# A change to a kernel

A Trainium2 kernel in Tile for eight cores. Each change is traced through the code before it is run; then its result is given, and at the end why.

## The inputs

From the reference program:

~~~python
D_MODEL = 1024
BATCH = 1
SEQ = 512
DEPTH = 1
PLE_DIM = 256
D_MIX = D_MODEL
HEAD_DIM = 64
RMS_EPS = 1e-6
CONV_W = D_MIX // 4
CONV_K = 3
NSA_HEADS = 6
NSA_KV_HEADS = 2
NSA_GROUP = NSA_HEADS // NSA_KV_HEADS
NSA_W = NSA_HEADS * HEAD_DIM
NSA_KV_W = NSA_KV_HEADS * HEAD_DIM
CMP_BLOCK = 32
CMP_STRIDE = 16
SLC_BLOCK = 64
SLC_TOPK = 16
WIN = 512
Q_BLOCK = 128
FORCE_SCORE = 1e4
DIL_PAIRS = ((128, 1), (512, 4), (2048, 16))
DIL_HEADS_PER_PAIR = 2
DIL_HEADS = DIL_HEADS_PER_PAIR * len(DIL_PAIRS)
DIL_W = DIL_HEADS * HEAD_DIM
DIL_BLOCK = 128
IN_SIZES = ((CONV_W,) * 4
            + (NSA_W,) + (NSA_KV_W,) * 6
            + (NSA_HEADS * 3, NSA_W)
            + (DIL_W,) * 4)
D_IN = sum(IN_SIZES)
kernel_name = "hymba_conv_nsa_dilated_hybrid"
_drawn_inputs = setup_float32
def setup_float32(seed: int = 0) -> dict:
    key = jax.random.key(0)
    ks = jax.random.split(key, 13)
    f32 = jnp.float32
    x = jax.random.normal(ks[0], (BATCH, SEQ, D_MODEL), f32)
    p = jax.random.normal(ks[1], (DEPTH, BATCH, SEQ, PLE_DIM), f32)
    norm_mix = 1.0 + 0.05 * jax.random.normal(ks[2], (DEPTH, D_MODEL), f32)
    w_in = jax.random.normal(ks[3], (DEPTH, D_MODEL, D_IN), f32) * D_MODEL ** -0.5
    conv_w = jax.random.normal(ks[4], (DEPTH, CONV_K, CONV_W), f32) * CONV_K ** -0.5
    conv_b = 0.02 * jax.random.normal(ks[5], (DEPTH, CONV_W), f32)
    cmp_pe = 0.5 * jax.random.normal(ks[6], (DEPTH, 2, CMP_BLOCK, HEAD_DIM), f32)
    cmp_w1 = jax.random.normal(ks[7], (DEPTH, 2, CMP_BLOCK * HEAD_DIM, HEAD_DIM), f32) * (CMP_BLOCK * HEAD_DIM) ** -0.5
    cmp_w2 = jax.random.normal(ks[8], (DEPTH, 2, HEAD_DIM, HEAD_DIM), f32) * HEAD_DIM ** -0.5
    w_out = jax.random.normal(ks[9], (DEPTH, D_MIX, D_MODEL), f32) * D_MIX ** -0.5
    w_ple_gate = jax.random.normal(ks[10], (DEPTH, D_MODEL, D_MODEL), f32) * D_MODEL ** -0.5
    w_ple_proj = jax.random.normal(ks[11], (DEPTH, PLE_DIM, D_MODEL), f32) * PLE_DIM ** -0.5
    norm_final = 1.0 + 0.05 * jax.random.normal(ks[12], (D_MODEL,), f32)
    return {"x": x, "p": p, "norm_mix": norm_mix, "w_in": w_in, "conv_w": conv_w,
            "conv_b": conv_b, "cmp_pe": cmp_pe, "cmp_w1": cmp_w1, "cmp_w2": cmp_w2,
            "w_out": w_out, "w_ple_gate": w_ple_gate, "w_ple_proj": w_ple_proj,
            "norm_final": norm_final}
def setup_float32(seed=0):
    import zlib
    import numpy as np
    out = dict(_drawn_inputs(seed))
    spreads = {}
    factors = {'conv_b': 8.0}
    for name, (base, spread) in spreads.items():
        noise = np.random.default_rng([zlib.crc32(name.encode()), seed]).standard_normal(out[name].shape)
        drawn = base * np.exp(spread * noise) if base else spread * noise
        out[name] = __import__('jax').numpy.asarray(drawn.astype(out[name].dtype))
    for name, factor in factors.items():
        out[name] = (out[name] * factor).astype(out[name].dtype)
    return out
def setup_inputs():
    return {k: jnp.asarray(v).astype(jnp.bfloat16) for k, v in setup_float32(0).items()}
~~~

## The kernel

This version passes the check below. Parts that the changes do not touch are left out, as marked.

~~~python
import ml_dtypes
import numpy as np
from concourse import mybir, bass
from concourse.libnrt import ArmIdentity
from concourse.kernels.custom_comms.operand import get_peer_info
BF = mybir.dt.bfloat16
F32 = mybir.dt.float32
I32 = mybir.dt.int32
AF = mybir.ActivationFunctionType
OP = mybir.AluOpType
AX = mybir.AxisListType
ET = mybir.EngineType
NEG = -1.0e30
ENGS = {ET.PE, ET.Activation, ET.DVE, ET.Pool}
EPS = 1e-6
GRP = [list(range(8))]
C_AB, C_AC, C_AH, C_AZ = 0, 256, 512, 768
C_NQ, C_KC, C_VC = 1024, 1408, 1536
C_KV = 1664
C_G, C_NZ = 2176, 2194
C_DQ, C_DK, C_DV, C_DZ = 2578, 2962, 3346, 3730
def input_shard_spec():
    return {"p": (None, None, ("core_a", "core_b", "hbm"), None)}
class Ctx:
    pass
def bc_mid(ap, n):
    return ap.unsqueeze(1).to_broadcast([ap.shape[0], n] + list(ap.shape[1:]))
def bc_last(ap, n):
    return ap.unsqueeze(len(ap.shape)).to_broadcast(list(ap.shape) + [n])
def silu_rows(c, pool, ps, rs, out, rows=slice(0, 128), nm="z"):
    nc = c.nc
    zh = pool.tile([128, 512], F32, name="zh", tag="zh", bufs=2)
    th = pool.tile([128, 512], F32, name="th", tag="th", bufs=2)
    nc.vector.scalar_tensor_tensor(zh[rows], ps, 0.5, rs, op0=OP.mult, op1=OP.mult)
    nc.scalar.activation(th[rows], zh[rows], AF.Tanh)
    if len(out.shape) == 3:
        v = lambda t: t[rows].rearrange("p (s t) -> p s t", s=8)
        nc.vector.scalar_tensor_tensor(out, v(th), 1.0, v(zh), op0=OP.add, op1=OP.mult)
    else:
        nc.vector.scalar_tensor_tensor(out, th[rows], 1.0, zh[rows], op0=OP.add, op1=OP.mult)
def proj_fm(c, psum, w, c0, m):
    nc = c.nc
    ps = psum.tile([128, 512], F32, name="pp", tag="pp", bufs=4)
    for k in range(8):
        nc.tensor.matmul(ps[0:m], lhsT=w[:, k, c0:c0 + m], rhs=c.xgv[:, k, :], start=(k == 0), stop=(k == 7))
    return ps
def warm(c, psum, n, tag="T"):
    if n:
        wu = psum.tile([128, 256], F32, name="wu", tag=tag, bufs=2)
        for i in range(n):
            c.nc.tensor.matmul(wu[:], lhsT=c.ones[:], rhs=c.ones2[:], start=True, stop=True)
def prep(c, psum, pool, krows, w):
    nc = c.nc
    if krows is not None:
        c.ksc = pool.tile([128, 1], F32, name="ksc")
        nc.vector.memset(c.ksc[:], 1.0)
        nc.vector.memset(c.ksc[krows], 0.125)
    gp = psum.tile([128, 16], BF, name="gp", tag="T", bufs=2)
    nc.tensor.transpose(gp[:], c.gr[:], c.ident[0:16, 0:16])
    nc.vector.tensor_copy(c.g16[:], gp[:, 0:8])
    ss = psum.tile([128, 512], F32, name="ss", tag="pp", bufs=4)
    pp = psum.tile([128, 512], F32, name="pp", tag="pp", bufs=4)
    def xg(t0, t1):
        sl = slice(8 * t0, 8 * t1)
        nc.vector.tensor_tensor(c.xg[:, sl].rearrange("p (t k) -> p t k", k=8), c.xT[:, sl].rearrange("p (t k) -> p t k", k=8),
                                bc_mid(c.g16[:], t1 - t0), op=OP.mult)
    def sumsq(t0, t1):
        for k in range(8):
            nc.tensor.matmul(ss[:, t0:t1], lhsT=c.ones[:], rhs=c.sqv[:, k, t0:t1], start=(k == 0), stop=(k == 7))
    def proj(t0, t1):
        for k in range(8):
            nc.tensor.matmul(pp[:, t0:t1], lhsT=w[:, k, :], rhs=c.xgv[:, k, t0:t1], start=(k == 0), stop=(k == 7))
# ... lines 73 to 83 left out
    c.rs = pool.tile([128, 512], F32, name="rs")
    ln = pool.tile([128, 512], F32, name="ln")
    nc.scalar.activation(ln[:], ss[:], AF.Ln, scale=1.0 / 1024.0, bias=c.eps[:])
    nc.scalar.activation(c.rs[:], ln[:], AF.Exp, scale=-0.5)
    nc.scalar.preload_act_table_set("exp_and_others")
    return pp
def prep_pool(c, pool, part=None):
    nc = c.nc
    if part in (None, 0):
        rsb = pool.tile([1, 512], BF, name="rsb")
        nc.gpsimd.tensor_copy(rsb[:], c.rs[0:1])
        c.rsb = rsb
        for n in range(8):
            nc.gpsimd.tensor_scalar(c.gfd[:, n], c.ident[:], c.gf32[:, n:n + 1], None, op0=OP.mult)
        nc.gpsimd.memset(c.F_in[:], 0.0)
    if part in (None, 1):
        nc.gpsimd.tensor_copy(c.xown[:], c.xTv[:, :, 64 * c.S:64 * c.S + 64])
def send(c, i):
    src, dst = ((c.K_out, c.K_in), (c.Z_out, c.Z_in), (c.E_out, c.E_in))[i]
    src = c.xT[:, 0:2048].rearrange("p (s f) -> p s f", s=8) if i == 1 and c.S < 6 else src[:]
    pat = {"rearrange": "R p S f -> S p R f"} if i else {"repeat": "R p f -> S p R f"}
    c.inc = getattr(c, "inc", {})
    c.inc[i] = c.cc.remote_dma_broadcast_einops(dst[:], src, remote_sem=c.cc.sems[i], **pat)
def recv(c, i):
    c.cc.wait_inc(c.cc.sems[i], c.inc[i], acquire=[(c.K_in, c.Z_in, c.E_in)[i][:]])
def rstd_tok(c, psum, pool, perms):
    nc = c.nc
    n = len(perms)
    pt = psum.tile([128, 16], F32, name="rt", tag="O", bufs=2)
    for i, sl in enumerate(perms):
        nc.tensor.matmul(pt[:, i:i + 1], lhsT=c.rsb[0:1, sl], rhs=c.ones[0:1, 0:1], start=True, stop=True)
    rsT = pool.tile([128, n], F32, name="rsT")
    nc.vector.tensor_copy(rsT[:], pt[:, 0:n])
    return rsT
def s2_prefetch(c, part, eng=None):
    dma = (eng or c.nc.sync).dma_start
    wo = c.ins["w_out"][0]
    wg = c.ins["w_ple_gate"][0].rearrange("(k p) n -> p k n", p=128)
    if part == 0:
        dma(out=c.pr[:], in_=c.ins["p"][0, 0])
        dma(out=c.wp[:], in_=c.ins["w_ple_proj"][0].rearrange("(k p) n -> p k n", p=128))
    elif part == 1:
        dma(out=c.wo[:, 6:8, :], in_=wo[0:256, :].rearrange("(j r) n -> r j n", j=2))
        dma(out=c.wo[0:64, 3:5, :], in_=wo[640:768, :].rearrange("(j r) n -> r j n", j=2))
        dma(out=c.wo[64:128, 3:5, :], in_=wo[768:896, :].rearrange("(j r) n -> r j n", j=2))
        dma(out=c.wo[:, 5, :], in_=wo[896:1024, :])
    elif part == 2:
        dma(out=c.wo[:, 0:3, :], in_=wo[256:640, :].rearrange("(j r) n -> r j n", j=3))
        for q in range(3):
            dma(out=c.wg[:, 2 * q:2 * q + 2, :], in_=wg[:, 2 * q:2 * q + 2, :])
    if part == 3:
        dma(out=c.wg[:, 6:8, :], in_=wg[:, 6:8, :])
def s2_pre_a(c, psum):
    nc = c.nc
    ptp = psum.tile([128, 128], BF, name="ptp", tag="O", bufs=2)
    for k in range(2):
        nc.tensor.transpose(ptp[:, 64 * k:64 * k + 64], c.pr[:, 128 * k:128 * k + 128], c.ident[0:64, 0:64])
    nc.scalar.copy(c.pT[:], ptp[:].rearrange("p (k t) -> p k t", k=2))
def s2_pre_b(c, psum):
    nc = c.nc
    ppp = psum.tile([128, 8, 64], F32, name="ppp", tag="pp", bufs=4)
    for n in range(8):
        for k in range(2):
            nc.tensor.matmul(ppp[:, n], lhsT=c.wp[:, k, 128 * n:128 * n + 128], rhs=c.pT[:, k], start=(k == 0), stop=(k == 1))
    return lambda: nc.scalar.activation(c.pph[:], ppp[:], AF.Copy, scale=0.5)
def s2_pre(c, psum):
    s2_pre_a(c, psum)
    s2_pre_b(c, psum)()
def role_A(c, S):
# ... lines 153 to 155 left out
    with tc.sbuf_pool(name="a%d" % S, bufs=1) as pool, tc.psum_pool(name="aps%d" % S, bufs=1) as psum:
        w2 = pool.tile([128, 8, 128], BF, name="wA2")
        w3 = pool.tile([128, 8, 128], BF, name="wA3")
        wv = pool.tile([128, 8, 73], BF, name="wAv")
# ... lines 160 to 173 left out
        with tc.manual_schedule(engines=ENGS):
            send(c, 0)
            cmask = pool.tile([128, 2, 32], BF, name="cmask")
# ... lines 177 to 193 left out
            kq = pool.tile([128, 512], BF, name="kq")
# ... lines 195 to 199 left out
            q01 = pool.tile([128, 512], BF, name="q01")
            nc.vector.tensor_tensor(q01[:], p3[:], rs[:], op=OP.mult)
            V = c.zt[:, 2048:2816].rearrange("p (i e) -> p i e", i=4)
            gt = pool.tile([128, 4, 9], F32, name="gt")
# ... lines 204 to 207 left out
            den = pool.tile([128, 4, 3], F32, name="den")
            def stage_S(i):
                for _ in S_steps(i):
                    pass
            def S_steps(i):
                n = 128 * (i + 1)
                P = {}
                for h in (2, 0, 1):
                    qt, kt = hq[h]
                    tag = "T" if i == 2 and h < 2 else "pp"
                    sp = psum.tile([128, 512], F32, name="S", tag=tag, bufs=2 if tag == "T" else 4)
# ... lines 219 to 221 left out
                    nm = pool.tile([128, 1], F32, name="nm", tag="nm", bufs=6)
# ... lines 223 to 226 left out
                    pr = pool.tile([128, 512], BF, name="pr", tag="pr", bufs=12)
                    nc.scalar.activation(pr[:, 0:n], sp[:, 0:n], AF.Exp, bias=nm[:], accum_out=den[:, i, h:h + 1])
                    P[h] = pr
            def stage_N(i):
                n = 128 * (i + 1)
                sc = pool.tile([128, 3], F32, name="sc", tag="sc", bufs=4)
                nc.vector.reciprocal(sc[:], den[:, i])
                nc.vector.tensor_tensor(sc[:], sc[:], gt[:, i].rearrange("p (h b) -> p h b", b=3)[:, :, 1 + b], op=OP.mult)
                Ps = []
                for h in range(3):
                    ps_ = pool.tile([128, 512], BF, name="ps", tag="ps", bufs=12)
                    nc.vector.tensor_scalar(ps_[:, 0:n], st[i][h][:, 0:n], sc[:, h:h + 1], None, op0=OP.mult)
                    Ps.append(ps_)
                st[i] = Ps
            def stage_T(i):
                n = 128 * (i + 1)
                out = []
                for h in range(3):
                    tp = psum.tile([128, 512], BF, name="T", tag="T" if h < 2 else "pp", bufs=2 if h < 2 else 4)
                    for _ in range((0, 4, 0, 5)[i] if h == 0 else 0):
                        nc.tensor.transpose(tp[:, 0:128], c.ident[:], c.ident[:])
                    for j in range(i + 1):
                        nc.tensor.transpose(tp[:, 128 * j:128 * j + 128], st[i][h][:, 128 * j:128 * j + 128], c.ident[:])
                    pt = pool.tile([128, 512], BF, name="pt", tag="pt", bufs=12)
                    (nc.vector.tensor_copy if h == 0 else nc.scalar.copy)(pt[:, 0:n], tp[:, 0:n])
                    out.append(pt)
                st[i] = out
            def stage_O(i):
                tag = "O" if b == 0 or i in own else "pp"
                o = psum.tile([128, 256], F32, name="O", tag=tag, bufs=2 if tag == "O" else 4)
                st["o%d" % i] = o
                for h in range(3):
                    for j in range(i + 1):
                        nc.tensor.matmul(Odst(o, h), lhsT=V[:, j, Vc(h)], rhs=st[i][h][:, 128 * j:128 * j + 128],
                                         start=(j == 0 and h < 2), stop=(j == i and i not in own), skip_group_check=True)
                if i not in own:
                    O_out(i)
            def Odst(o, h):
                return o[64 * h:64 * h + 64, 0:128] if h < 2 else o[:, 128:256]
            def Vc(h):
                return slice(64, 128) if h < 2 else slice(64, 192) if g == 0 else slice(0, 128)
            def stage_Ocmp(i):
                for h in range(3):
                    nc.tensor.matmul(Odst(st["o%d" % i], h), lhsT=vz[0:96, h, Vc(h)], rhs=st["pcT"][0:96, (i - 2 * b) * 128:(i - 2 * b) * 128 + 128],
                                     start=False, stop=True, skip_group_check=True)
                O_out(i)
            def O_out(i):
                o = st["o%d" % i]
                (nc.scalar.copy if i % 2 == 0 else nc.vector.tensor_copy)(
                    c.E_out[:, 2 * i:2 * i + 2].rearrange("p s (m t) -> p m s t", m=2), o[:].rearrange("p (m s t) -> p m s t", m=2, s=2))
            SC = pool.tile([128, 2, 3, 32], F32, name="SC")
            SCf = SC[:].rearrange("p i h n -> p (i h) n")
            def cmp_S():
                sa = psum.tile([128, 2, 3, 32], F32, name="sa", tag="pp", bufs=4)
                nc.tensor.matmul(sa[:], lhsT=c.ident[:], rhs=cmask[:].unsqueeze(2).to_broadcast([128, 2, 3, 32]), start=True, stop=False, skip_group_check=True)
                for h, (qt, kt) in enumerate(((q01, kc0), (q01, kc1), (kq, kc1))):
                    for ib in range(2):
                        i = 2 * b + ib
                        nc.tensor.matmul(sa[:, ib, h], lhsT=qt[:, 128 * i:128 * i + 128], rhs=kt, start=False,
                                         stop=True, skip_group_check=True)
                saf = sa[:].rearrange("p i h n -> p (i h) n")
                mx = pool.tile([128, 6], F32, name="cmx")
                nc.vector.tensor_reduce(mx[:], saf, axis=AX.X, op=OP.max)
                nc.vector.tensor_tensor(SCf, saf, bc_last(mx[:], 32), op=OP.subtract)
                st["PC"] = PC = pool.tile([128, 6, 32], F32, name="PC")
                nc.scalar.activation(PC[:], SCf, AF.Exp)
            def cmp_N():
                PC = st["PC"]
                dn = pool.tile([128, 6], F32, name="cdn")
                st["PCb"] = PCb = pool.tile([128, 6, 32], BF, name="PCb")
                nc.vector.tensor_reduce(dn[:], PC[:], axis=AX.X, op=OP.add)
                yield
                nc.vector.reciprocal(dn[:], dn[:])
                yield
                nc.vector.tensor_tensor(dn[:].rearrange("p (i h) -> p i h", h=3), dn[:].rearrange("p (i h) -> p i h", h=3),
                                        gt[:, 2 * b:2 * b + 2].rearrange("p i (h b) -> p i h b", b=3)[:, :, :, 0], op=OP.mult)
                yield
                nc.vector.tensor_tensor(PCb[:], PC[:], bc_last(dn[:], 32), op=OP.mult)
                yield
            def cmp_T():
                PCb = st["PCb"]
                tpc = psum.tile([128, 256], BF, name="tpc", tag="pp", bufs=4)
                for _ in range(3):
                    nc.tensor.transpose(tpc[:, 0:128], c.ident[:], c.ident[:])
                for ib in range(2):
                    nc.tensor.transpose(tpc[0:96, 128 * ib:128 * ib + 128], PCb[:, 3 * ib:3 * ib + 3].rearrange("p h n -> p (h n)"), c.ident[:])
                pcT = pool.tile([96, 256], BF, name="pcT")
                nc.scalar.copy(pcT[:], tpc[0:96])
                st["pcT"] = pcT
            def stage_V():
                rsT = rstd_tok(c, psum, pool, [slice(128 * i, 128 * i + 128) for i in range(4)])
                pv = psum.tile([128, 4, 73], F32, name="pv", tag="O", bufs=2)
                for i in range(4):
                    for k in range(8):
                        nc.tensor.matmul(pv[:, i], lhsT=c.xgv[:, k, 128 * i:128 * i + 128], rhs=wv[:, k, :],
                                         start=(k == 0), stop=(k == 7))
                nc.vector.tensor_tensor(gt[:], pv[:, :, 64:73], bc_last(rsT[:], 9), op=OP.mult)
                nc.vector.tensor_tensor(V[:, :, 64:128], pv[:, :, 0:64], bc_last(rsT[:], 64), op=OP.mult)
                nc.scalar.activation(gt[:], gt[:], AF.Tanh, scale=0.5)
            stage_S(3)
            S2 = S_steps(2)
            next(S2)
            stage_V()
            for _ in S2:
                pass
            nc.vector.tensor_scalar(gt[:], gt[:], 0.5, 0.5, op0=OP.mult, op1=OP.add)
            stage_N(3)
            stage_S(1)
# ... lines 335 to 342 left out
            stage_N(0)
            pph_out = s2_pre_b(c, psum)
            cN = cmp_N()
            next(cN)
            stage_T(1)
            pph_out()
            next(cN)
            next(cN)
            next(cN)
            stage_O(3)
            stage_T(0)
            cmp_T()
            stage_O(2)
            stage_O(1)
            stage_O(0)
            stage_Ocmp(own[1])
            stage_Ocmp(own[0])
            warm(c, psum, 2)
def role_C(c, S):
    j = S - 4
    nc, tc, ins = c.nc, c.tc, c.ins
    win = ins["w_in"][0].rearrange("(k p) n -> p k n", p=128)
    def hc(base, p):
        o = base + 64 * (2 * p + j)
        return win[:, :, o:o + 64]
    with tc.sbuf_pool(name="c%d" % S, bufs=1) as pool, tc.psum_pool(name="cps%d" % S, bufs=1) as psum:
        wqk = [pool.tile([128, 8, 128], BF, name="wqk%d" % p) for p in range(3)]
        wv = pool.tile([128, 8, 192], BF, name="wv")
# ... lines 371 to 376 left out
        mB = pool.tile([128, 1152], BF, name="mB")
        m4 = mB[:, 1024:1152]
        mBv = mB[:, 0:1024].rearrange("p (c n) -> p c n", c=4)
        wz = pool.tile([128, 8, 128], BF, name="wz")
# ... lines 381 to 390 left out
        with tc.manual_schedule(engines=ENGS):
# ... lines 392 to 402 left out
            nm = pool.tile([128, 3, 4], F32, name="cnm")
            den = pool.tile([128, 3, 4], F32, name="cden")
            P0 = pool.tile([128, 4, 256], BF, name="P0")
            P12 = pool.tile([128, 2, 4, 128], BF, name="P12")
            def qk_evac(pi, ps):
                q, k = qk[pi]
                nc.vector.tensor_tensor(perm(q[0:64]), nat(ps[0:64]), nat(rs[0:64]), op=OP.mult)
                nc.vector.scalar_tensor_tensor(perm(k[0:64]), nat(ps[64:128]), 0.125, nat(rs[64:128]), op0=OP.mult, op1=OP.mult)
            def S12(pi):
                q, k = qk[pi]
                mm = c.tri[:] if pi == 1 else m4
                sp = psum.tile([128, 4, 128], F32, name="S12", tag="pp", bufs=4)
                for cc in range(4):
                    cs = slice(128 * cc, 128 * cc + 128)
                    nc.tensor.matmul(sp[:, cc], lhsT=q[:, cs], rhs=k[:, cs], start=True, stop=False)
                    nc.tensor.matmul(sp[:, cc], lhsT=c.ident[:], rhs=mm, start=False, stop=True)
                nc.vector.tensor_reduce(nm[:, pi], sp[:], axis=AX.X, op=OP.max, negate=True)
                for cc in range(4):
                    nc.scalar.activation(P12[:, pi - 1, cc], sp[:, cc], AF.Exp, bias=nm[:, pi, cc:cc + 1], accum_out=den[:, pi, cc:cc + 1])
            for ag in range(4):
                src = p0[0:64, 128 * ag:128 * ag + 128].rearrange("p (a c) -> p c a", c=4)
                r_ = rs[0:64, 128 * ag:128 * ag + 128].rearrange("p (a c) -> p c a", c=4)
                nc.vector.tensor_tensor(zq[0:64, :, ag, 32 * ag:32 * ag + 32], src, r_, op=OP.mult)
            nc.vector.scalar_tensor_tensor(k0[0:64], p0[64:128], 0.125, rs[64:128], op0=OP.mult, op1=OP.mult)
            p1 = proj_fm(c, psum, wqk[1], 0, 128)
            qk_evac(1, p1)
            for cc in range(4):
                sp = psum.tile([128, 256], F32, name="S0", tag="pp", bufs=4)
                nc.tensor.matmul(sp[:], lhsT=c.ident[:], rhs=mBv[:, cc], start=True, stop=False)
                nc.tensor.matmul(sp[:, 128:256], lhsT=zq[:, cc, 0], rhs=k0[:, 0:128], start=False, stop=False)
                for ag in range(1, 4):
# ... lines 434 to 436 left out
            S12(1)
            p2 = proj_fm(c, psum, wqk[2], 0, 128)
            qk_evac(2, p2)
            pz = proj_fm(c, psum, wz, 0, 128)
            szA = pool.tile([128, 512], BF, name="szA")
            silu_rows(c, pool, pz[:], rs[:], szA[:])
            S12(2)
            sl = [slice(128 * i, 128 * i + 128) for i in range(4)] + [bass.DynSlice(i, 128, step=4) for i in range(4)]
            M = pool.tile([128, 4], F32, name="cM")
            nc.vector.tensor_tensor(M[:], nm[:, 0], nm[:, 1], op=OP.min)
            nc.vector.tensor_tensor(M[:], M[:], nm[:, 2], op=OP.min)
            e = pool.tile([128, 3, 4], F32, name="ce")
            nc.vector.tensor_tensor(e[:], bc_mid(M[:], 3), nm[:], op=OP.subtract)
            nc.scalar.activation(e[:], e[:], AF.Exp)
            rsT = rstd_tok(c, psum, pool, sl)
            s2_pre_a(c, psum)
            pvb = psum.tile([128, 4, 128], F32, name="pvb", tag="pp", bufs=4)
            for i in range(4):
                for k in range(8):
                    nc.tensor.matmul(pvb[:, i], lhsT=c.xgv[:, k, bass.DynSlice(i, 128, step=4)], rhs=wv[:, k, 64:192], start=(k == 0), stop=(k == 7))
            pva = psum.tile([128, 4, 64], F32, name="pva", tag="pp", bufs=4)
            for i in range(4):
                for k in range(8):
                    nc.tensor.matmul(pva[:, i], lhsT=c.xgv[:, k, 128 * i:128 * i + 128], rhs=wv[:, k, 0:64], start=(k == 0), stop=(k == 7))
            warm(c, psum, 4)
            V12 = pool.tile([128, 4, 128], BF, name="V12")
            nc.vector.tensor_tensor(V12[:], pvb[:], bc_last(rsT[:, 4:8], 128), op=OP.mult)
            nc.vector.tensor_tensor(den[:], den[:], e[:], op=OP.mult)
            tot = pool.tile([128, 4], F32, name="ctot")
            nc.vector.tensor_reduce(tot[:], den[:].rearrange("p a b -> p b a"), axis=AX.X, op=OP.add)
            nc.vector.reciprocal(tot[:], tot[:])
            nc.vector.tensor_tensor(e[:], e[:], bc_mid(tot[:], 3), op=OP.mult)
            Q0 = pool.tile([128, 4, 256], BF, name="Q0")
            Q12 = pool.tile([128, 2, 4, 128], BF, name="Q12")
            for cc in range(4):
                nc.vector.tensor_scalar(Q12[:, 0, cc], P12[:, 0, cc], e[:, 1, cc:cc + 1], None, op0=OP.mult)
                nc.scalar.activation(Q12[:, 1, cc], P12[:, 1, cc], AF.Copy, scale=e[:, 2, cc:cc + 1])
            for cc in range(4):
                nc.vector.tensor_scalar(Q0[:, cc], P0[:, cc], e[:, 0, cc:cc + 1], None, op0=OP.mult)
            PT0 = pool.tile([128, 2, 4, 128], BF, name="PT0")
            PT12 = pool.tile([128, 2, 512], BF, name="PT12")
            def tr12(pi):
                tp = psum.tile([128, 512], BF, name="T", tag="T", bufs=2)
                for cc in range(4):
                    nc.tensor.transpose(tp[:, 128 * cc:128 * cc + 128], Q12[:, pi, cc], c.ident[:])
                (nc.scalar.copy if pi else nc.vector.tensor_copy)(PT12[:, pi], tp[:])
            def tr0(s):
                tp = psum.tile([128, 512], BF, name="T0", tag="pp", bufs=4)
                for cc in range(4):
                    nc.tensor.transpose(tp[:, 128 * cc:128 * cc + 128], Q0[:, cc, 128 * s:128 * s + 128], c.ident[:])
                (nc.vector.tensor_copy if s else nc.scalar.copy)(PT0[:, s], tp[:].rearrange("p (c a) -> p c a", c=4))
            tr12(0)
            tr12(1)
            tr0(1)
            tr0(0)
            V0 = pool.tile([128, 4, 64], BF, name="V0")
            nc.vector.tensor_tensor(V0[:], pva[:], bc_last(rsT[:, 0:4], 64), op=OP.mult)
            R3 = slice(64 * j, 64 * j + 64)
            o01 = psum.tile([128, 512], F32, name="o01", tag="O", bufs=2)
            o2 = psum.tile([128, 512], F32, name="o2", tag="O", bufs=2)
# ... lines 497 to 516 left out
def role_V(c, S):
    nc, tc, ins = c.nc, c.tc, c.ins
    win = ins["w_in"][0].rearrange("(k p) n -> p k n", p=128)
    with tc.sbuf_pool(name="d%d" % S, bufs=1) as pool, tc.psum_pool(name="dps%d" % S, bufs=1) as psum:
        W = {}
        for nm_, eng, base in (("ac", nc.scalar, C_AC), ("ah", nc.scalar, C_AH), ("az", nc.sync, C_AZ), ("ab", nc.sync, C_AB)):
            W[nm_] = pool.tile([128, 8, 256], BF, name="w" + nm_)
            eng.dma_start(out=W[nm_][:], in_=win[:, :, base:base + 256])
        cvr = pool.tile([4, 256], BF, name="cvr")
        nc.sync.dma_start(out=cvr[0:3], in_=ins["conv_w"][0])
        nc.sync.dma_start(out=cvr[3:4], in_=ins["conv_b"][:, :])
        s2_prefetch(c, 0)
        s2_prefetch(c, 1)
        s2_prefetch(c, 2)
        s2_prefetch(c, 3)
        zo = c.Z_out[:].rearrange("p s (m t) -> p s m t", m=4)
        v3 = lambda t: t[:].rearrange("p (s t) -> p s t", s=8)
        with tc.manual_schedule(engines=ENGS):
            send(c, 0)
            us = [pool.tile([128, 514], BF, name="u%d" % j) for j in range(2)]
            for u in us:
                nc.gpsimd.memset(u[:, 0:2], 0.0)
            def mul(ps, nm_):
                t = pool.tile([128, 512], BF, name=nm_, tag=nm_, bufs=2)
                nc.vector.tensor_tensor(t[:], ps[:], c.rs[:], op=OP.mult)
                return t
            pac = prep(c, psum, pool, None, W["ac"][:, :, 0:128])
            rs = c.rs
            ac = mul(pac, "ac")
            cv = pool.tile([128, 2, 4], F32, name="cv")
            cvd = pool.tile([128, 2, 3, 128], BF, name="cvd")
            szs = []
            ys = []
            for j in range(2):
                pah = proj_fm(c, psum, W["ah"], 128 * j, 128)
                if j == 0:
                    for jj in range(2):
                        pcv = psum.tile([128, 4], BF, name="pcv", tag="T", bufs=2)
                        nc.tensor.transpose(pcv[:], cvr[:, 128 * jj:128 * jj + 128], c.ident[0:4, 0:4])
                        nc.vector.tensor_copy(cv[:, jj], pcv[:])
                        for i in range(3):
                            nc.gpsimd.tensor_scalar(cvd[:, jj, i], c.ident[:], cv[:, jj, i:i + 1], None, op0=OP.mult)
                    prep_pool(c, pool)
                    nc.gpsimd.memset(c.E_out[:], 0.0)
                    nc.gpsimd.memset(zo[:, :, 2:4], 0.0)
                    recv(c, 0)
                ah = mul(pah, "ah")
                nc.vector.tensor_tensor(us[j][:, 2:514], ac[:], ah[:], op=OP.mult)
                if j == 0:
                    pac = proj_fm(c, psum, W["ac"], 128, 128)
                    ac = mul(pac, "ac")
            for j in range(2):
                paz = proj_fm(c, psum, W["az"], 128 * j, 128)
                sz = pool.tile([128, 512], F32, name="sz%d" % j)
                silu_rows(c, pool, paz[:], rs[:], sz[:])
                py = psum.tile([128, 512], F32, name="py", tag="O", bufs=2)
                for i in range(3):
                    nc.tensor.matmul(py[:], lhsT=cvd[:, j, i], rhs=us[j][:, i:i + 512], start=(i == 0), stop=(i == 2))
                y = pool.tile([128, 512], BF, name="y%d" % j)
                nc.vector.scalar_tensor_tensor(y[:], py[:], cv[:, j, 3:4], sz[:], op0=OP.add, op1=OP.mult)
                ys.append(y)
            for j in range(2):
                pab = proj_fm(c, psum, W["ab"], 128 * j, 128)
                ab = mul(pab, "ab")
                nc.vector.tensor_tensor(zo[:, :, j], v3(ab), v3(ys[j]), op=OP.mult)
            s2_pre(c, psum)
def role_K(c, S):
    nc, tc, ins = c.nc, c.tc, c.ins
    win = ins["w_in"][0].rearrange("(k p) n -> p k n", p=128)
    with tc.sbuf_pool(name="d%d" % S, bufs=1) as pool, tc.psum_pool(name="dps%d" % S, bufs=1) as psum:
        wk = pool.tile([128, 8, 256], BF, name="wk")
        wz = pool.tile([128, 8, 512], BF, name="wz")
        cw1 = pool.tile([128, 32, 64], BF, name="cw1")
        pen = pool.tile([32, 2, 64], BF, name="pen")
        cw2 = pool.tile([128, 128], BF, name="cw2")
        for g in range(2):
            for v in range(2):
                o, b_ = 128 * g + 64 * v, C_KC + 128 * v + 64 * g
                (nc.sync if g and v else nc.scalar).dma_start(out=wk[:, :, o:o + 64], in_=win[:, :, b_:b_ + 64])
        for kv in range(2):
            nc.sync.dma_start(out=cw1[64 * kv:64 * kv + 64], in_=ins["cmp_w1"][0, kv].rearrange("(l e) o -> e l o", e=64))
# ... lines 598 to 602 left out
        nc.sync.dma_start(out=wz[:, :, 384:512], in_=win[:, :, C_DZ + 256:C_DZ + 384])
        s2_prefetch(c, 0)
        s2_prefetch(c, 1)
        zo = c.Z_out[:].rearrange("p s (m t) -> p s m t", m=4)
        with tc.manual_schedule(engines=ENGS):
            hk = c.zt[0:64, 1024:1088].rearrange("p (g n) -> p g n", g=2)
            hv = c.zt[:, 1088:1152].rearrange("p (g n) -> p g n", g=2)
            KC = pool.tile([128, 16, 2, 34], BF, name="KC")
            for g in range(2):
                if g == 0:
                    p1 = prep(c, psum, pool, None, wk[:, :, 0:128])
                    rs = c.rs
                else:
                    p1 = psum.tile([128, 512], F32, name="pp", tag="pp", bufs=4)
                    for k in range(8):
                        nc.tensor.matmul(p1[:], lhsT=wk[:, k, 128 * g:128 * g + 128], rhs=c.xgv[:, k, :], start=(k == 0), stop=(k == 7))
                    pe = psum.tile([128, 32], BF, name="peT", tag="T", bufs=2)
                    nc.tensor.transpose(pe[:], pen[:].rearrange("l v e -> l (v e)"), c.ident[0:32, 0:32])
                    nc.scalar.copy(KC[:, :, :, 0], bc_last(pe[:, 0:16], 2))
                    nc.scalar.copy(KC[:, :, :, 33], bc_last(pe[:, 16:32], 2))
                nc.vector.tensor_tensor(KC[:, :, g, 1:33], p1[:].rearrange("p (n j) -> p j n", j=16),
                                        rs[:].rearrange("p (n j) -> p j n", j=16), op=OP.mult)
            pcs = []
            for kv in range(2):
                r = slice(64 * kv, 64 * kv + 64)
                pc = psum.tile([128, 2, 64], F32, name="pc%d" % kv, tag="O", bufs=2)
                for l in range(32):
                    if l < 16:
                        nc.tensor.matmul(pc[r, :, 0:32], lhsT=cw1[r, l], rhs=KC[r, l, :, 0:32], start=(l == 0), stop=False, skip_group_check=True)
                    else:
                        nc.tensor.matmul(pc[r, :, 1:33], lhsT=cw1[r, l], rhs=KC[r, l - 16, :, 2:34], start=False, stop=(l == 31), skip_group_check=True)
                pcs.append(pc)
            pz = proj_fm(c, psum, wz, 0, 128)
            zc = pool.tile([128, 2, 31], F32, name="czc")
            tcn = pool.tile([128, 2, 31], F32, name="ctn")
            for kv in range(2):
                r, pc = slice(64 * kv, 64 * kv + 64), pcs[kv]
                nc.vector.tensor_scalar(zc[r], pc[r, :, 1:32], pc[r, 0, 0:1], pc[r, 0, 32:33], op0=OP.add, op1=OP.add)
            nc.scalar.activation(tcn[:], zc[:], AF.Tanh, scale=0.5)
            nc.vector.scalar_tensor_tensor(hk[:, :, 0:31], tcn[0:64], 1.0, zc[0:64], op0=OP.add, op1=OP.mult)
            nc.vector.scalar_tensor_tensor(hv[64:128, :, 0:31], tcn[64:128], 1.0, zc[64:128], op0=OP.add, op1=OP.mult)
            pk = psum.tile([128, 64], F32, name="pk", tag="O", bufs=2)
            nc.tensor.matmul(pk[:], lhsT=cw2[0:64], rhs=hk.rearrange("p g n -> p (g n)"), start=True, stop=True)
            pvc = psum.tile([128, 64], F32, name="pvc", tag="O", bufs=2)
            nc.tensor.matmul(pvc[0:64], lhsT=hv[64:128].rearrange("p g n -> p (g n)"), rhs=cw2[64:128, 0:64], start=True, stop=True)
            nc.vector.tensor_scalar(c.K_out[:, 0:64], pk[:], 0.0625, None, op0=OP.mult)
            nc.scalar.activation(c.K_out[0:64, 64:128], pvc[0:64], AF.Copy, scale=0.5)
            send(c, 0)
            gate = pool.tile([1, 64], BF, name="gate")
            nc.sync.dma_start(out=gate[:], in_=c.K_out[0:1, 0:64])
            s2_prefetch(c, 2)
            s2_prefetch(c, 3)
            prep_pool(c, pool)
            nc.gpsimd.memset(c.E_out[:], 0.0)
            recv(c, 0)
            silu_rows(c, pool, pz[:], rs[:], zo[:, :, 0])
            for m in range(1, 4):
                pz = proj_fm(c, psum, wz, 128 * m, 128)
                silu_rows(c, pool, pz[:], rs[:], zo[:, :, m])
            s2_pre(c, psum)
def s2(c, S):
    nc, tc = c.nc, c.tc
    with tc.psum_pool(name="ps2%d" % S, bufs=1) as ps2, tc.sbuf_pool(name="s2%d" % S, bufs=1) as sp, \
            tc.manual_schedule(engines={ET.PE, ET.Activation, ET.DVE}):
        phs = [ps2.tile([128, 4, 64], F32, name="ph%d" % hf) for hf in range(2)]
        for n in range(8):
            nc.tensor.matmul(phs[n // 4][:, n % 4], lhsT=c.ident[:], rhs=c.xown[:, n], start=(n % 4 == 0), stop=False, skip_group_check=True)
        Zv = c.Z_in[:].rearrange("p r (m t) -> p r m t", m=4)
        pt3 = [ps2.tile([128, 2, 128], F32, name="pt3%d" % i) for i in range(2)]
        def wo_mm(hf, ks, last=False):
            for k, y in ks:
                for n in range(4 * hf, 4 * hf + 4):
                    nc.tensor.matmul(phs[hf][:, n - 4 * hf], lhsT=c.wo[:, k, 128 * n:128 * n + 128], rhs=y, start=False,
                                     stop=(last and k == ks[-1][0]), skip_group_check=True)
        def dummy(n):
            for _ in range(n):
                nc.tensor.matmul(pt3[0][:], lhsT=c.ones[:], rhs=c.ones2[:], start=True, stop=True)
        send(c, 1)
        recv(c, 1)
        send(c, 2)
        recv(c, 2)
        early = [(6, Zv[:, 6, 0]), (7, Zv[:, 6, 1])]
        dummy(4 if S < 6 else 10 if S == 6 else 15)
        wo_mm(0, early)
        wo_mm(1, early)
        dummy(0 if S < 6 else 3)
        Ev = c.E_in[:].rearrange("p r (m t) -> p r m t", m=2)
        t0 = sp.tile([128, 2, 2, 64], BF, name="t0")
        h02 = sp.tile([128, 2, 64], BF, name="h02")
        h15 = sp.tile([128, 2, 64], BF, name="h15")
        nc.vector.tensor_tensor(t0[:], Ev[:, 0:4:2, 0:2], Ev[:, 1:4:2, 0:2], op=OP.add)
        nc.vector.tensor_tensor(h02[:], t0[:, :, 0], Zv[:, 7, 0:3:2], op=OP.mult)
        for i in range(2):
            r = slice(64 * i, 64 * i + 64)
            nc.vector.tensor_tensor(h15[r, 0], t0[r, i, 1], Zv[r, 7, 1], op=OP.mult)
        for i in range(2):
            r = slice(64 * i, 64 * i + 64)
# ... lines 700 to 706 left out
        h2b = sp.tile([128, 8, 64], BF, name="h2b")
        nc.scalar.copy(h2b[:, 0:4], phs[0][:])
        nc.vector.tensor_copy(h2b[:, 4:8], phs[1][:])
        h2p = sp.tile([128, 8, 64], BF, name="h2p")
        nc.vector.tensor_tensor(h2p[:, 0:4], phs[0][:], c.pph[:, 0:4], op=OP.add)
        nc.vector.tensor_tensor(h2p[:, 4:8], phs[1][:], c.pph[:, 4:8], op=OP.add)
        h3 = sp.tile([128, 8, 64], BF, name="h3")
        sq3 = sp.tile([128, 8, 64], BF, name="sq3")
        th = sp.tile([128, 8, 64], BF, name="th2")
        pgs = [ps2.tile([128, 2, 64], F32, name="pg%d" % q, tag="pg%d" % q, bufs=1) for q in range(4)]
# ... lines 717 to 726 left out
        def g1(q):
            s = slice(2 * q, 2 * q + 2)
            nc.vector.tensor_tensor(th[:, s], th[:, s], c.pph[:, s], op=OP.mult)
        def g2(q):
            s = slice(2 * q, 2 * q + 2)
            nc.vector.tensor_tensor(h3[:, s], th[:, s], h2p[:, s], op=OP.add)
            for i in range(2):
                n = 2 * q + i
                hf = n // 4
                nc.tensor.matmul(pt3[n % 4 // 2][64 * hf:64 * hf + 64, n % 2], lhsT=h3[:, n], rhs=c.gfd[:, n], start=True, stop=True)
        ss3 = ps2.tile([128, 1], F32, name="ss3", tag="pg0", bufs=1)
        def ss_mm(ns):
            for n in ns:
                for hf in range(2):
                    nc.tensor.matmul(ss3[64 * hf:64 * hf + 64], lhsT=sq3[:, n], rhs=c.ones[:, 0:1], start=(n == 0), stop=(n == 7))
# ... lines 742 to 753 left out
        r3 = sp.tile([128, 1], F32, name="r3")
# ... lines 755 to 762 left out
def kernel(tc, ins, outs):
# ... lines 764 to 768 left out
    with tc.sbuf_pool(name="common", bufs=1) as pool:
        c.xT = pool.tile([128, 4096], BF, name="xT")
        c.xg = pool.tile([128, 4096], BF, name="xg")
        c.sq = pool.tile([128, 4096], BF, name="sq")
        c.xTv, c.xgv, c.sqv = [t[:].rearrange("p (t k) -> p k t", k=8) for t in (c.xT, c.xg, c.sq)]
        c.gr = pool.tile([16, 128], BF, name="gr")
        c.g16 = pool.tile([128, 8], BF, name="g16")
        c.gf32 = pool.tile([128, 8], F32, name="gf32")
        c.gfd = pool.tile([128, 8, 128], BF, name="gfd")
# ... lines 778 to 783 left out
        c.pr = pool.tile([64, 256], BF, name="pr")
        c.pT = pool.tile([128, 2, 64], BF, name="pT")
        c.pph = pool.tile([128, 8, 64], BF, name="pph")
        c.wo = pool.tile([128, 8, 1024], BF, name="wo")
        c.wg = pool.tile([128, 8, 1024], BF, name="wg")
        c.wp = pool.tile([128, 2, 1024], BF, name="wp")
        c.xown = pool.tile([128, 8, 64], BF, name="xown")
        c.E_out = pool.tile([128, 8, 128], BF, name="E_out")
        c.F_in = pool.tile([128, 2048], F32, name="F_in")
        c.F_out = pool.tile([128, 512], BF, name="F_out")
        c.Z_out = pool.tile([128, 8, 256], BF, name="Z_out")
        c.Z_in = pool.tile([128, 8, 256], BF, name="Z_in")
        c.E_in = pool.tile([128, 8, 128], BF, name="E_in")
        c.K_out = pool.tile([128, 128], BF, name="K_out")
        c.K_in = pool.tile([128, 8, 128], BF, name="K_in")
        c.ident = pool.tile([128, 128], BF, name="ident")
        c.tri = pool.tile([128, 128], BF, name="tri")
        c.ones2 = pool.tile([128, 256], BF, name="ones2")
        c.ones = c.ones2[:, 0:128]
        c.one32 = pool.tile([1, 1], F32, name="one32")
        c.eps = pool.tile([128, 1], F32, name="eps")
# ... lines 805 to 807 left out
        zt = pool.tile([128, 2304], F32, name="zt")
# ... lines 809 to 815 left out
        with tc.psum_pool(name="ps0", bufs=1) as ps0:
            w0 = ps0.tile([128, 256], F32, name="w0")
            for n in range(16):
                nc.tensor.matmul(w0[:], lhsT=c.ones[:], rhs=c.ones2[:], start=True, stop=True)
        with tc.collective(replica_groups=GRP, shared_outs=[c.E_in[:], c.Z_in[:], c.K_in[:]], sems=3) as c.cc:
            for arm in tc.Switch(7 - pid, 8):
                S = c.S = 7 - arm
# ... lines 823 to 831 left out
        F_out, F_in = c.F_out, c.F_in[:].bitcast(BF).rearrange("p (r f) -> p r f", r=8)
        with tc.collective(replica_groups=GRP, shared_outs=[F_in], sems=4) as cc:
            place = {a.logical: a.pa for a in (ArmIdentity(k, n=128) for k in range(128))}
            halves = [slice(0, 64), slice(64, 128)]
            for arm in tc.SwitchCoreId([ET.Pool, ET.SP], n=128):
# ... lines 837 to 843 left out
                else:
                    cc.wait_entry_barrier(synchronizes=[F_in])
                    for gr, ranks in enumerate((range(1, 4), range(4, 8))):
                        rs = slice(ranks[0], ranks[-1] + 1)
                        inc = sum(get_peer_info(pas[q], pas[0]).peer_dma_mask.bit_count() for q in ranks)
                        for h, p in enumerate(halves):
                            cc.wait_inc(cc.sems[2 * gr + h], inc, acquire=[F_in[p, rs]])
                            nc.sync.dma_start(out=ov[h, :, rs], in_=F_in[p, rs])
~~~

## The check

Each version is built for the chip and then run in the instruction-level simulator with its race detector on. The run must end, and the outputs must be finite and agree with the reference within bounds. A version can fail by a data race, a semaphore race, a deadlock, NaN or inf, wrong values, a read of memory that it has not written, or a refusal by the build. The simulator fills memory that was never written with NaN and refuses most reads of bytes that still belong to an earlier tile. Tile gives a tile its slot at its first write; tiles of one tag take their slots in the order in which the code first writes them, while other ready work may be reordered; a deadlock over slots is found when the kernel is built.

## Change 1, to the kernel above

~~~diff
--- before.py
+++ after.py
@@ -95,7 +95,8 @@
         c.rsb = rsb
         for n in range(8):
             nc.gpsimd.tensor_scalar(c.gfd[:, n], c.ident[:], c.gf32[:, n:n + 1], None, op0=OP.mult)
-        nc.gpsimd.memset(c.F_in[:], 0.0)
+        if c.S == 0:
+            nc.gpsimd.memset(c.F_in[:], 0.0)
     if part in (None, 1):
         nc.gpsimd.tensor_copy(c.xown[:], c.xTv[:, :, 64 * c.S:64 * c.S + 64])
 def send(c, i):
@@ -129,7 +130,7 @@
         dma(out=c.wo[:, 5, :], in_=wo[896:1024, :])
     elif part == 2:
         dma(out=c.wo[:, 0:3, :], in_=wo[256:640, :].rearrange("(j r) n -> r j n", j=3))
-        for q in range(3):
+        for q in range(2 if c.S in (4, 5) else 3):
             dma(out=c.wg[:, 2 * q:2 * q + 2, :], in_=wg[:, 2 * q:2 * q + 2, :])
     if part == 3:
         dma(out=c.wg[:, 6:8, :], in_=wg[:, 6:8, :])
@@ -251,22 +252,20 @@
                     (nc.vector.tensor_copy if h == 0 else nc.scalar.copy)(pt[:, 0:n], tp[:, 0:n])
                     out.append(pt)
                 st[i] = out
-            def stage_O(i):
+            def stage_O(i, heads):
                 tag = "O" if b == 0 or i in own else "pp"
                 o = psum.tile([128, 256], F32, name="O", tag=tag, bufs=2 if tag == "O" else 4)
                 st["o%d" % i] = o
-                for h in range(3):
+                for h in heads:
                     for j in range(i + 1):
                         nc.tensor.matmul(Odst(o, h), lhsT=V[:, j, Vc(h)], rhs=st[i][h][:, 128 * j:128 * j + 128],
-                                         start=(j == 0 and h < 2), stop=(j == i and i not in own), skip_group_check=True)
-                if i not in own:
-                    O_out(i)
+                                         start=(j == 0 and (h < 2) == (heads[0] < 2)), stop=(j == i and i not in own), skip_group_check=True)
             def Odst(o, h):
                 return o[64 * h:64 * h + 64, 0:128] if h < 2 else o[:, 128:256]
             def Vc(h):
                 return slice(64, 128) if h < 2 else slice(64, 192) if g == 0 else slice(0, 128)
-            def stage_Ocmp(i):
-                for h in range(3):
+            def stage_Ocmp(i, heads):
+                for h in heads:
                     nc.tensor.matmul(Odst(st["o%d" % i], h), lhsT=vz[0:96, h, Vc(h)], rhs=st["pcT"][0:96, (i - 2 * b) * 128:(i - 2 * b) * 128 + 128],
                                      start=False, stop=True, skip_group_check=True)
                 O_out(i)
@@ -306,8 +305,6 @@
             def cmp_T():
                 PCb = st["PCb"]
                 tpc = psum.tile([128, 256], BF, name="tpc", tag="pp", bufs=4)
-                for _ in range(3):
-                    nc.tensor.transpose(tpc[:, 0:128], c.ident[:], c.ident[:])
                 for ib in range(2):
                     nc.tensor.transpose(tpc[0:96, 128 * ib:128 * ib + 128], PCb[:, 3 * ib:3 * ib + 3].rearrange("p h n -> p (h n)"), c.ident[:])
                 pcT = pool.tile([96, 256], BF, name="pcT")
@@ -345,18 +342,27 @@
             cN = cmp_N()
             next(cN)
             stage_T(1)
-            pph_out()
             next(cN)
             next(cN)
             next(cN)
-            stage_O(3)
+            P01, P10 = (0, 1, 2), (2, 0, 1)
+            stage_O(3, P10)
+            if 3 not in own:
+                O_out(3)
             stage_T(0)
+            stage_O(2, P10)
             cmp_T()
-            stage_O(2)
-            stage_O(1)
-            stage_O(0)
-            stage_Ocmp(own[1])
-            stage_Ocmp(own[0])
+            if 2 not in own:
+                O_out(2)
+            stage_O(1, P10)
+            if 1 not in own:
+                O_out(1)
+            stage_O(0, P01)
+            if 0 not in own:
+                O_out(0)
+            pph_out()
+            stage_Ocmp(own[1], P10)
+            stage_Ocmp(own[0], P01)
             warm(c, psum, 2)
 def role_C(c, S):
     j = S - 4
@@ -439,7 +445,6 @@
             qk_evac(2, p2)
             pz = proj_fm(c, psum, wz, 0, 128)
             szA = pool.tile([128, 512], BF, name="szA")
-            silu_rows(c, pool, pz[:], rs[:], szA[:])
             S12(2)
             sl = [slice(128 * i, 128 * i + 128) for i in range(4)] + [bass.DynSlice(i, 128, step=4) for i in range(4)]
             M = pool.tile([128, 4], F32, name="cM")
@@ -448,6 +453,10 @@
             e = pool.tile([128, 3, 4], F32, name="ce")
             nc.vector.tensor_tensor(e[:], bc_mid(M[:], 3), nm[:], op=OP.subtract)
             nc.scalar.activation(e[:], e[:], AF.Exp)
+            zh = pool.tile([128, 512], F32, name="zh")
+            nc.vector.scalar_tensor_tensor(zh[:], pz[:], 0.5, rs[:], op0=OP.mult, op1=OP.mult)
+            zth = pool.tile([128, 512], F32, name="zth")
+            nc.scalar.activation(zth[:], zh[:], AF.Tanh)
             rsT = rstd_tok(c, psum, pool, sl)
             s2_pre_a(c, psum)
             pvb = psum.tile([128, 4, 128], F32, name="pvb", tag="pp", bufs=4)
@@ -473,6 +482,7 @@
                 nc.scalar.activation(Q12[:, 1, cc], P12[:, 1, cc], AF.Copy, scale=e[:, 2, cc:cc + 1])
             for cc in range(4):
                 nc.vector.tensor_scalar(Q0[:, cc], P0[:, cc], e[:, 0, cc:cc + 1], None, op0=OP.mult)
+            nc.vector.scalar_tensor_tensor(szA[:], zth[:], 1.0, zh[:], op0=OP.add, op1=OP.mult)
             PT0 = pool.tile([128, 2, 4, 128], BF, name="PT0")
             PT12 = pool.tile([128, 2, 512], BF, name="PT12")
             def tr12(pi):
@@ -534,6 +544,8 @@
         with tc.manual_schedule(engines=ENGS):
             send(c, 0)
             us = [pool.tile([128, 514], BF, name="u%d" % j) for j in range(2)]
+            nc.gpsimd.memset(c.E_out[:], 0.0)
+            nc.gpsimd.memset(zo[:, :, 2:4], 0.0)
             for u in us:
                 nc.gpsimd.memset(u[:, 0:2], 0.0)
             def mul(ps, nm_):
@@ -557,8 +569,6 @@
                         for i in range(3):
                             nc.gpsimd.tensor_scalar(cvd[:, jj, i], c.ident[:], cv[:, jj, i:i + 1], None, op0=OP.mult)
                     prep_pool(c, pool)
-                    nc.gpsimd.memset(c.E_out[:], 0.0)
-                    nc.gpsimd.memset(zo[:, :, 2:4], 0.0)
                     recv(c, 0)
                 ah = mul(pah, "ah")
                 nc.vector.tensor_tensor(us[j][:, 2:514], ac[:], ah[:], op=OP.mult)
@@ -574,11 +584,16 @@
                     nc.tensor.matmul(py[:], lhsT=cvd[:, j, i], rhs=us[j][:, i:i + 512], start=(i == 0), stop=(i == 2))
                 y = pool.tile([128, 512], BF, name="y%d" % j)
                 nc.vector.scalar_tensor_tensor(y[:], py[:], cv[:, j, 3:4], sz[:], op0=OP.add, op1=OP.mult)
-                ys.append(y)
+                yr = pool.tile([128, 512], F32, name="yr%d" % j)
+                nc.vector.tensor_tensor(yr[:], y[:], rs[:], op=OP.mult)
+                ys.append(yr)
             for j in range(2):
-                pab = proj_fm(c, psum, W["ab"], 128 * j, 128)
-                ab = mul(pab, "ab")
-                nc.vector.tensor_tensor(zo[:, :, j], v3(ab), v3(ys[j]), op=OP.mult)
+                for t0, t1 in ((0, 512),) if j == 0 else ((0, 256), (256, 512)):
+                    pab = psum.tile([128, 512], F32, name="pab", tag="pp", bufs=4)
+                    for k in range(8):
+                        nc.tensor.matmul(pab[:, t0:t1], lhsT=W["ab"][:, k, 128 * j:128 * j + 128], rhs=c.xgv[:, k, t0:t1],
+                                         start=(k == 0), stop=(k == 7))
+                    nc.vector.tensor_tensor(zo[:, t0 // 64:t1 // 64, j], v3(pab)[:, t0 // 64:t1 // 64], v3(ys[j])[:, t0 // 64:t1 // 64], op=OP.mult)
             s2_pre(c, psum)
 def role_K(c, S):
     nc, tc, ins = c.nc, c.tc, c.ins
@@ -605,6 +620,7 @@
         s2_prefetch(c, 1)
         zo = c.Z_out[:].rearrange("p s (m t) -> p s m t", m=4)
         with tc.manual_schedule(engines=ENGS):
+            nc.gpsimd.memset(c.E_out[:], 0.0)
             hk = c.zt[0:64, 1024:1088].rearrange("p (g n) -> p g n", g=2)
             hv = c.zt[:, 1088:1152].rearrange("p (g n) -> p g n", g=2)
             KC = pool.tile([128, 16, 2, 34], BF, name="KC")
@@ -651,15 +667,14 @@
             gate = pool.tile([1, 64], BF, name="gate")
             nc.sync.dma_start(out=gate[:], in_=c.K_out[0:1, 0:64])
             s2_prefetch(c, 2)
-            s2_prefetch(c, 3)
             prep_pool(c, pool)
-            nc.gpsimd.memset(c.E_out[:], 0.0)
             recv(c, 0)
             silu_rows(c, pool, pz[:], rs[:], zo[:, :, 0])
             for m in range(1, 4):
                 pz = proj_fm(c, psum, wz, 128 * m, 128)
                 silu_rows(c, pool, pz[:], rs[:], zo[:, :, m])
             s2_pre(c, psum)
+            s2_prefetch(c, 3, nc.scalar)
 def s2(c, S):
     nc, tc = c.nc, c.tc
     with tc.psum_pool(name="ps2%d" % S, bufs=1) as ps2, tc.sbuf_pool(name="s2%d" % S, bufs=1) as sp, \
@@ -677,9 +692,9 @@
         def dummy(n):
             for _ in range(n):
                 nc.tensor.matmul(pt3[0][:], lhsT=c.ones[:], rhs=c.ones2[:], start=True, stop=True)
-        send(c, 1)
+        for i in (1, 2) if S < 6 else (2, 1):
+            send(c, i)
         recv(c, 1)
-        send(c, 2)
         recv(c, 2)
         early = [(6, Zv[:, 6, 0]), (7, Zv[:, 6, 1])]
         dummy(4 if S < 6 else 10 if S == 6 else 15)
~~~

### Trace

1. The hunks, in order.
 - `prep_pool`: `memset(c.F_in[:], 0.0)` now runs only where `c.S == 0`. SBUF tile `F_in`, Pool.
 - `s2_prefetch` part 2: `range(2 if c.S in (4, 5) else 3)`. SBUF tile `wg`, chunks 2q to 2q+1.
 - `role_A`: `stage_O(i, heads)` and `stage_Ocmp(i, heads)`, new `start` expression, `O_out` called from outside. Tags `O` and `pp`.
 - `cmp_T`: three filler transposes into `tpc` removed.
 - `role_A` tail: new head orders, `cmp_T` later, `pph_out()` after `O_out(0)`.
 - `role_C`, three hunks: `silu_rows` replaced by `zh`, `zth` and a later write of `szA`; `pz` is held longer.
 - `role_V`: memsets of `E_out` and `zo[:, :, 2:4]` earlier; new `yr`; `pab` split in two tiles for j = 1.
 - `role_K`: `E_out` memset first; part 3 of the prefetch moves to the end, on `nc.scalar`.
 - `s2`: both sends precede both receives, in an order set by S.

2. `F_in`. Does a core other than 0 read its own `F_in`? The printed receiver waits `cc.wait_inc(cc.sems[2 * gr + h], inc, acquire=[F_in[p, rs]])` and reads `F_in[p, rs]` for ranks 1 to 3 and 4 to 7. The increment is computed with `get_peer_info(pas[q], pas[0])`, so the data goes to rank 0. There the memset is kept, and `cc.wait_entry_barrier(synchronizes=[F_in])` stands before the wait. Rank slot 0 is not in either printed range. The arm selection and the sending side are in left-out lines. The printed lines show no reader on another core.

3. `wg`. The chunks needed are 0 to 7, since `c.wg` is `[128, 8, 1024]` and the view is `"(k p) n -> p k n"` over 1024 rows of `w_ple_gate`. Old part 2: q = 0 writes `wg[:, 0:2]`, q = 1 writes `2:4`, q = 2 writes `4:6`. Part 3 writes `6:8`. The union is all 8.
 New part 2 for S = 0: q runs 0, 1, 2, unchanged. For S = 4: q runs 0, 1, so it writes `0:2` and `2:4` and stops. For S = 5 the same. Part 3 is still `dma(out=c.wg[:, 6:8, :], in_=wg[:, 6:8, :])`.

4. Which role has S = 4 and 5? `j = S - 4` with `R3 = slice(64 * j, 64 * j + 64)` makes these the two `role_C` cores. Is `wg[:, 4:6]` loaded elsewhere for them? No hunk of the diff adds a load of it: the `role_C` hunks touch only `szA`, `zh` and `zth`, and the hunk offsets add up without an unshown edit. Another load would have to sit in an unchanged, left-out line, which would have loaded the same bytes twice in the passing version. The printed lines give no other writer, so on these two cores chunks 4 and 5 have none.

5. Are the chunks read? `s2` runs for every S, and its gate accumulators are `pgs = [ps2.tile([128, 2, 64], ...) ...]` for 8 output blocks. The gate matmuls are in left-out lines, but `w_ple_gate` has 1024 contraction rows and `c.h2b` supplies 8 chunks (`h2b[:, 0:4]`, `h2b[:, 4:8]`), so a correct product takes all 8 chunks of `wg`. `wg` lives in the `common` pool, open for the entire kernel, so its bytes belong to no earlier tile. They hold the simulator's NaN fill. Every output block sums over k, so every gate value of the 64 tokens of cores 4 and 5 becomes NaN, then `th`, `h3` and the output rows. No stage between clips NaN in the printed lines: `g1` multiplies and `g2` adds.

6. `stage_O` flags. `heads = (0, 1, 2)`: `start` at j = 0 for h = 0 and 1, false for h = 2, as before. `heads = (2, 0, 1)`: `heads[0] < 2` is False, so `start` is true only for h = 2, j = 0, which covers all 128 partitions. Heads 0 and 1 then write columns 0:128 with clear bits. The Trainium skill's PSUM page says a `first_mm` clears the bits of the bank on the written quadrants, and a later matmul overwrites where the bit is clear. First trip i = 3: h = 2 with j = 0..3, then h = 0 overwrites at j = 0 and adds for j = 1..3. Last trip i = 0 uses the old order. `stage_Ocmp` adds with `start=False`. The sums are the same.

7. Slots in the tail of `role_A`. For b = 0 all four outputs are tag `O`, 2 slots: o3 and o2 take both, `O_out(3)` frees one for o1, `O_out(2)` precedes o0. With own = 0, 1, o1 and o0 remain until `stage_Ocmp`, the last uses. For b = 1, o3 and o2 hold the `O` slots and o1, o0 use `pp`. `ppp` now holds one of four `pp` slots until `pph_out()`. Can that block o1? The `pp` tiles after `ppp` are the h = 2 `T` of stages 1 and 0, `tpc` and then o1. The `T` of stage 1 is released by its ScalarE copy before o1 is written, so a slot is free if slots come from whatever is free. A strict rotation would make o1 wait for `ppp`; slots are drawn from a free pool, so this closes.

8. `role_C`. `pz` stays in `pp` until the new `zh` read, with only S12(2) in between; four slots hold `p2`, `pz` and the two `S12` tiles. `zh` has one PSUM input, legal for VectorE. `zth` is written by Tanh before `szA` reads it, and the Trainium skill's ScalarE page places tanh in `exp_and_others`. The removed `silu_rows` wrote the same `szA` formula.

9. `role_V`. `yr` is written for j = 0 and 1 before the second loop. For j = 1 the first `pab` writes columns 0:256 and is read as blocks 0:4; the second writes 256:512 and is read as blocks 4:8. Each read stays in written columns. `pab` is the only PSUM input. The memsets cover columns m = 2, 3 of `zo`; the products write m = 0, 1.

10. `role_K`. The `E_out` memset moves earlier with nothing before it writing `E_out`. Part 3 on `nc.scalar` is still issued, writing `wg[:, 6:8]` before `s2` reads it through Tile's dependency. All 8 chunks are loaded for K.

11. `s2` sends. `c.inc[1]` and `c.inc[2]` are both set before `recv(c, 1)`. The semaphores `sems[1]` and `sems[2]` are distinct, so the sending order of S = 6 and 7 does not let one increment meet the other wait. No send now stands behind a receive, so no circular wait appears.

12. Weighing. Only step 4 remains open to failure, and it holds on every schedule: cores 4 and 5 contract over `wg[:, 4:6]`, which nothing printed writes. Since those bytes belong to no earlier tile, the read is expected to surface as NaN in the output rather than as a refusal. The forecast is NaN, with the read-of-unwritten-memory label as the near alternative.

Verdict before the run: it produces NaN or inf (chance of passing: 10 in 100).

### Result

The version read memory that it had not written, or went out of bounds.

~~~text
concourse.bass_interp.WorkerFailure: Worker process crashed during simulation: 5 (exit code 1), 6 (exit code 1)
Worker 5 raised RuntimeError: Attempt to read data for sbuf tensor wg_122 (id: 17) accessed memory that's uninitialized
(The other workers' errors are in this exception's `raised`, and on stderr.)
~~~

## Trying a fix

Step 4 found it: `wg[:, 4:6]` has no printed writer for S = 4 and 5. Worker 5's message names that tensor, `wg_122`; worker 6's own message is not shown. Part 3 can supply the deferred chunks, and is likely called in `role_C`, since only it loads `wg[:, 6:8]`.

~~~diff
--- before.py
+++ after.py
@@ -134,5 +134,6 @@
             dma(out=c.wg[:, 2 * q:2 * q + 2, :], in_=wg[:, 2 * q:2 * q + 2, :])
     if part == 3:
-        dma(out=c.wg[:, 6:8, :], in_=wg[:, 6:8, :])
+        for q in ((2, 3) if c.S in (4, 5) else (3,)):
+            dma(out=c.wg[:, 2 * q:2 * q + 2, :], in_=wg[:, 2 * q:2 * q + 2, :])
 def s2_pre_a(c, psum):
     nc = c.nc
~~~

Parts 2 and 3 together now write all eight chunks of `wg` for every S, each chunk once, so the gate product reads only loaded bytes. The patch adds no tile and no space, and Tile orders the DMA before the reads. The risk is the unseen message of worker 6: if its number does not stand for one of the two `role_C` cores, a second fault remains. The left-out call of part 3 is the lesser risk. Chance of passing: 80 in 100.

The patched version passed the check.

The pass, not run on a chip, confirms that part 3 runs on both `role_C` cores and that nothing else failed behind the refusal, worker 6 included; it does not show which core worker 6 was. The call of part 3 there was a guess at left-out lines, which the pass bears out. The patch cures the fault and keeps the shortened part 2; restoring `range(3)` would give that up.

## Why change 1 failed

The rule is the check's own: a matmul's read of bytes that the version has not written is refused. Before the change, `for q in range(3)` in part 2 wrote chunks 0 to 5 on every core that called it, and part 3 wrote chunks 6 and 7. A chip would be harmed: the gate matmuls would take whatever SBUF held in place of weights, and the gate of those cores' tokens would be wrong (not run).

The trace in hindsight. The forecast named the right cause but the wrong form: it expected NaN, and the run refused the read. Step 4 decided the case, with step 3's count of chunks.
False: step 5's "every gate value of the 64 tokens of cores 4 and 5 becomes NaN", which carries the fill on into the output rows, and step 12's "NaN in the output rather than as a refusal"; the read itself was refused, so no NaN reached an output. Step 5 also writes `c.h2b` for a tile that the code names `h2b`, a slip that changes nothing in its argument.
Steps 4 and 5 rested on left-out lines, for another load and for the gate matmuls; the message and the pass together bear both out for worker 5's core. Step 2 left the sending arm of the last collective open, and step 7 took free-pool slots as given; the patched version keeps those lines and passes.

To carry over. When a change shortens a per-core prefetch loop, add up the ranges loaded on each core against the chunks the consumer contracts over, and find the line that loads the remainder there; a matmul's read of never-written bytes is refused, even where the rest of the tile is written.
